# A change to a kernel

A Trainium2 kernel in raw Bass. Each change is traced through the code before it is run; then its result is given, and at the end why.

## The inputs

From the reference program:

~~~python
D_MODEL = 1024
BATCH = 1
SEQ = 128
DEPTH = 2
DEC_BATCH = 1
DEC_SEQ = 128
PAST_LEN = 128
GRID_W = 64
MIX_WIDTH = D_MODEL
HEAD_DIM = 64
ATT_WIDTH = MIX_WIDTH // 2
N_ATT_HEADS = ATT_WIDTH // HEAD_DIM
N_KV_HEADS = N_ATT_HEADS // 4
ML_WIDTH = MIX_WIDTH - ATT_WIDTH
N_ML_HEADS = 4
ML_HEAD_DIM = ML_WIDTH // N_ML_HEADS
MLSTM_CHUNK = 64
Q_BLOCK = 128
ROPE_BASE = 10000.0
N_EXPERTS = 16
N_EXPERT_GROUPS = 4
EXPERTS_PER_GROUP = N_EXPERTS // N_EXPERT_GROUPS
TOP_K = 2
D_EXPERT = 512
EPS = 1e-6
IN_WIDTHS = (ATT_WIDTH, N_KV_HEADS * HEAD_DIM, N_KV_HEADS * HEAD_DIM,
             ML_WIDTH, ML_WIDTH, ML_WIDTH, ML_WIDTH, 2 * N_ML_HEADS, 2 * N_ML_HEADS)
D_IN = sum(IN_WIDTHS)
kernel_name = 'hybrid_mlstm_gqa_grouped_moe_diffusion_step'
_drawn_inputs = setup_inputs
def setup_inputs(seed: int = 0) -> dict:
    key = jax.random.key(seed)
    ks = jax.random.split(key, 26)
    nrm = lambda k, shape, s=1.0: jax.random.normal(k, shape, jnp.float32) * s
    L = DEPTH
    return {
        'x_prompt': nrm(ks[0], (BATCH, SEQ, D_MODEL)),
        'x_sample': nrm(ks[1], (DEC_BATCH, DEC_SEQ, D_MODEL)),
        'c': nrm(ks[2], (DEC_BATCH, D_MODEL)),
        'cache_k': nrm(ks[3], (DEC_BATCH, L, PAST_LEN, N_KV_HEADS, HEAD_DIM)),
        'cache_v': nrm(ks[4], (DEC_BATCH, L, PAST_LEN, N_KV_HEADS, HEAD_DIM)),
        'state_C': nrm(ks[5], (DEC_BATCH, L, 2, N_ML_HEADS, ML_HEAD_DIM, ML_HEAD_DIM), 0.3),
        'state_n': nrm(ks[6], (DEC_BATCH, L, 2, N_ML_HEADS, ML_HEAD_DIM), 0.3),
        'state_m': nrm(ks[7], (DEC_BATCH, L, 2, N_ML_HEADS), 0.5),
        'c_ctx': nrm(ks[8], (D_MODEL,)),
        'w_mod': nrm(ks[9], (L, D_MODEL, 6 * D_MODEL), 0.5 * D_MODEL ** -0.5),
        'b_mod': nrm(ks[10], (L, 6 * D_MODEL), 0.02),
        'g_mix': 1.0 + nrm(ks[11], (L, D_MODEL), 0.1),
        'g_ffn': 1.0 + nrm(ks[12], (L, D_MODEL), 0.1),
        'w_in': nrm(ks[13], (L, D_MODEL, D_IN), D_MODEL ** -0.5),
        'b_igate': nrm(ks[14], (L, 2, N_ML_HEADS), 0.1),
        'b_fgate': jnp.linspace(3.0, 6.0, N_ML_HEADS, dtype=jnp.float32) + nrm(ks[15], (L, 2, N_ML_HEADS), 0.1),
        'g_q': 1.0 + nrm(ks[16], (L, HEAD_DIM), 0.1),
        'g_k': 1.0 + nrm(ks[17], (L, HEAD_DIM), 0.1),
        'g_mh': 1.0 + nrm(ks[18], (L, ML_WIDTH), 0.1),
        'w_out': nrm(ks[19], (L, MIX_WIDTH, D_MODEL), MIX_WIDTH ** -0.5),
        'w_router': nrm(ks[20], (D_MODEL, N_EXPERTS), D_MODEL ** -0.5),
        'b_router': nrm(ks[21], (N_EXPERTS,), 0.01),
        'w_e_gate': nrm(ks[22], (L, N_EXPERTS, D_MODEL, D_EXPERT), D_MODEL ** -0.5),
        'w_e_up': nrm(ks[23], (L, N_EXPERTS, D_MODEL, D_EXPERT), D_MODEL ** -0.5),
        'w_e_down': nrm(ks[24], (L, N_EXPERTS, D_EXPERT, D_MODEL), D_EXPERT ** -0.5),
    }
def setup_inputs(seed=0):
    import zlib
    import numpy as np
    out = dict(_drawn_inputs(seed))
    spreads = {}
    factors = {'g_q': 5.595, 'state_m': 2.681}
    for name, (base, spread) in spreads.items():
        noise = np.random.default_rng([zlib.crc32(name.encode()), seed]).standard_normal(out[name].shape)
        drawn = base * np.exp(spread * noise) if base else spread * noise
        out[name] = __import__('jax').numpy.asarray(drawn.astype(out[name].dtype))
    for name, factor in factors.items():
        out[name] = (out[name] * factor).astype(out[name].dtype)
    return out
~~~

## The kernel

This version passes the check below. Parts that the changes do not touch are left out, as marked.

~~~python
from collections import deque
from contextlib import ExitStack
import numpy as np
import concourse.bass as bass
from concourse import mybir
F32 = mybir.dt.float32
I32 = mybir.dt.int32
BF16 = mybir.dt.bfloat16
ALU = mybir.AluOpType
ACT = mybir.ActivationFunctionType
AX_X = mybir.AxisListType.X
P = 128
D = 1024
KD = D // P
DEPTH = 2
NB = 2
# ... lines 17 to 24 left out
E = 16
# ... lines 26 to 32 left out
PAIRS = E // 2
QUADS = E // 4
QW4 = 4 * SLOTS
MOD = 6 * D
MODC = MOD // P
QW = (NQ + NKV) * HD
GATE0 = 2816
NG = 16
RING = 7
BESIDE = (7, 8)
OVER = 9
SCRATCH = 2048
WB = 512
ROWS_L = MODC + KD + KD + MH + 8
A_GMIX, A_GFFN, A_GMH, A_N0 = MODC, MODC + KD, MODC + 2 * KD, MODC + 2 * KD + MH
C_ID, C_KEEP, C_COS, C_SIN, C_IOTA, C_TIE, C_SELG, C_SELR, C_END = (
# ... lines 49 to 55 stand in the diff
    out = np.zeros((P, C_END), np.float32)
    out[:, C_ID:C_ID + P] = np.eye(P)
    out[:, C_KEEP:C_KEEP + P] = t[:, None] <= t[None, :]
    out[:, C_KEEP + P:C_KEEP + 2 * P] = t[:, None] >= t[None, :]
    half = HD // 2
    freqs = (np.float32(ROPE_BASE) ** (-np.arange(0, half, 2, dtype=np.float32) / np.float32(half)))
    row = (t // GRID_W).astype(np.float32)[:, None] * freqs[None, :]
    col = (t % GRID_W).astype(np.float32)[:, None] * freqs[None, :]
    out[:, C_COS:C_COS + HD] = np.concatenate([np.cos(row), np.cos(row), np.cos(col), np.cos(col)], 1)
    out[:, C_SIN:C_SIN + HD] = np.concatenate([-np.sin(row), np.sin(row), -np.sin(col), np.sin(col)], 1)
    out[:, C_IOTA:C_IOTA + P] = t[None, :] + 1
    out[:, C_TIE:C_TIE + 16] = np.where(np.arange(4)[None, :] < np.arange(4)[:, None], np.float32(0.0),
                                        np.finfo(np.float32).tiny).reshape(1, 16)
# ... lines 69 to 91 left out
def bank_plan():
# ... lines 93 to 95 left out
    def put(key, bank, signalled=True):
        plan[key] = (bank, uses[bank], fulls[bank])
        uses[bank] += 1
        fulls[bank] += signalled
# ... lines 100 to 106 left out
    for l in range(DEPTH):
# ... lines 108 to 149 left out
        turn("nT")
        for b in range(NB):
            turn(("mlT", b))
        for sec in later_sections(l)[1:]:
            put(("modrow", *sec), 7)
            put(("modcol", *sec), 7)
        for i in range(4):
            turn(("mix", i))
        put(("shiftdot", l), 5)
        put(("ssq2", l), 6)
        for b in range(NB):
            put((("logits", b), l), 4 + b)
        turn("router")
# ... lines 163 to 168 stand in the diff
            put((("scat", i), l), 4 + i)
        for pair in range(PAIRS):
            put((("gate", pair), l), 1)
            put((("up", pair), l), 2)
            if pair % 2 == 1 and pair < PAIRS - 1:
                for i in range(4):
                    put((("gather", pair // 2 + 1, i), l), i % 2)
            put((("turn", pair), l), 3)
            put((("down", pair, 0), l), 3)
            put((("down", pair, 1), l), 2)
        for i in range(4):
            put((("y", i), l), 4 + i)
    for r in range(4):
# ... lines 182 to 189 left out
    def put(key):
        slot = order.popleft()
        plan[key] = (slot, uses.get(slot, 0), last.get(slot))
        uses[slot] = uses.get(slot, 0) + 1
        last[slot] = key
        order.append(slot)
# ... lines 196 to 220 left out
def build(nc, t):
    banks, weights = bank_plan(), weight_plan()
    with ExitStack() as ctx:
        def sem(name):
            return ctx.enter_context(nc.semaphore(name))
        def sb(name, shape, dt=F32, where=ctx):
            return where.enter_context(nc.sbuf_tensor(name, shape, dt))
# ... lines 228 to 230 left out
        ones = sb("ones", [P, P])
# ... lines 232 to 238 left out
        wr = sb("wr", [P, KD, E])
        gbc = sb("gbc", [64, DEPTH, 2])
        gqk = sb("gqk", [P, DEPTH, 2, HD])
        brt = sb("brt", [P, E])
# ... lines 243 to 256 left out
        sdot = sb("sdot", [NB, E])
# ... lines 258 to 261 left out
        keep = cst[:, C_KEEP:C_KEEP + 2 * P].rearrange("p (d t) -> p d t", d=2)
# ... lines 263 to 290 left out
        with ExitStack() as experts:
            over = sb("over", [P, KD * WB], where=experts)
            lists = sb("lists", [P, KD, TOK], where=experts)
            xe = sb("xe", [P, KD, 4 * PLACES], where=experts)
# ... lines 295 to 297 left out
            rt = sb("rt", [P, 11, 32], where=experts)
            beside = sb("beside", [P, len(BESIDE), KD * WB], where=experts)
        sq2 = xe
        h2 = lists
        htok = hT.ap().rearrange("p k t -> p (k t)").rearrange("p (b k c) -> p b k c", b=NB, k=KD)
        pick = lists[:, 0:4, :].rearrange("p k t -> p (k t)").rearrange("p (b e c) -> p b e c", b=NB, e=E)
# ... lines 304 to 307 left out
        awr = early[:, 0:(KD * NB + 1) * E]
# ... lines 309 to 316 left out
        otok = sq2[:, :, :].rearrange("p k t -> p (k t)").rearrange("p (b d) -> p b d", b=NB)
# ... lines 318 to 329 left out
        names = ("ones_set cond_exp cond_silu mod_ready square_a square_v xr_ready h_a h_v h_p gate_plus awr_ready sdot_ready log1p scan_diff scan_exp "
# ... lines 331 to 333 left out
        (ones_set, cond_exp, cond_silu, mod_ready, square_a, square_v, xr_ready, h_a, h_v, h_p, gate_plus, awr_ready, sdot_ready, log1p, scan_diff, scan_exp,
# ... lines 335 to 346 left out
        def full(eng, key):
            bank, _, n = banks[key]
            eng.wait_ge(bank_full[bank], n + 1)
            return ps[bank]
        def taken(eng, *keys):
            for key in keys:
                bank, n, _ = banks[key]
                eng.wait_ge(bank_read[bank], n + 1)
        def free(key):
            return bank_read[banks[key][0]]
        def mod_row(l, s):
            n = section_slots(l, s)
            return ring[:, weights["mod", l, s, n - 1][0], 0:n * P]
        def stepper(eng, done_steps):
            noted = [0]
            def note(ins):
                noted[0] += 1
                ins.then_inc(done_steps, 1)
            def settle():
                eng.wait_ge(done_steps, noted[0])
            def step(ins):
                note(ins)
# ... lines 369 to 375 stand in the diff
            if slot < RING:
                return ring[:, slot, :]
            return over[:, :] if slot == OVER else beside[:, slot - RING, :]
        def turned(p):
            return p % 2 if p < PAIRS - 2 else 0
        def out_rows(p):
            if p < PAIRS - 2:
                return (slice(0, 64), p % 2), (slice(64, P), 1 - p % 2)
            return ((slice(0, P), p % 2),)
        def spill_weights(k):
            return slot_space(SPILL_SLOTS[k])
        def squares_before(l, which):
            return 8 * l + 4 * which - (l > 0 and which == 1)
        def heads_of(i):
            return range(4 * (i // 2) + i % 2, 4 * (i // 2) + 4, 2) if i < 4 else range(i - 4, NQ, 2)
        def per_col(ap, width):
            return ap.unsqueeze(len(ap.shape)).broadcast_to([*ap.shape, width])
        def repeat(ap, n):
            return ap.unsqueeze(1).broadcast_to([ap.shape[0], n, *ap.shape[1:]])
        block = ctx.enter_context(nc.Block())
        @block.sync
        def _(sp):
# ... lines 398 to 459 left out
            for l in range(DEPTH):
# ... lines 461 to 496 left out
                with sp.If(largest(sp, l) > SLOTS):
# ... lines 498 to 501 left out
                    with sp.Fori(0, E) as e:
# ... lines 503 to 506 left out
                    sp.wait_ge(spill_turn[l], SPILLS * E + 1)
# ... lines 508 to 514 left out
        def _(pe):
            def begin(key):
                bank, n, _ = banks[key]
                if n > 0:
                    pe.wait_ge(bank_read[bank], n)
                return ps[bank]
            def done(key, ins):
                ins.then_inc(bank_full[banks[key][0]], 1)
# ... lines 523 to 561 left out
            def norm_sums(key, square, n, ks, first, last):
# ... lines 563 to 566 left out
                for k in ks:
                    mm = pe.matmul(bank[:, 0:TOK], ones[:, :], square[:, k, :], start=first and k == ks[0],
# ... lines 569 to 571 left out
            def norm_parts(l, b):
                key = (("ssq1part", b), l)
                bank = begin(key)
                for half in range(2):
# ... lines 576 to 579 left out
                    for j in range(4):
                        mm = pe.matmul(bank[32 * j:32 * j + 32, 0:P], ones[:, 0:32], sq[:, 4 * half + j, b * P:(b + 1) * P],
                                       start=(half == 0), stop=(half == 1))
                done(key, mm)
            def norm_total(l, b):
# ... lines 585 to 587 left out
                done(key, pe.matmul(bank[:, 0:P], ones[:, :], rstd[:, b * P:(b + 1) * P], start=True, stop=True))
# ... lines 589 to 592 left out
            def raw_logits(l, i):
# ... lines 594 to 598 left out
                for k in (2 * i, 2 * i + 1):
                    for b in range(NB):
                        q, c = 32 * (k % 4), (NB * k + b) * E
# ... lines 602 to 633 left out
            for l in range(DEPTH):
# ... lines 635 to 658 left out
                def project(g, which=range(NB), fresh=False, ks=range(KD)):
                    _, width = PROJ[g]
                    w = block_of(g, ks)[:, 0:KD * width].rearrange("p (k n) -> p k n", k=KD)
                    for b in which:
                        bank = begin(((g, b), l)) if ks[0] == 0 else ps[banks[(g, b), l][0]]
                        for k in ks:
                            if fresh:
                                ready, n = (h_v, HV_STEPS) if k % 2 else (h_a, HA_STEPS)
# ... lines 667 to 689 left out
                def gates():
# ... lines 691 to 693 left out
                    pe.wait_ge(h_a, HA_STEPS * l + 8)
                    pe.wait_ge(h_v, HV_STEPS * l + 8)
# ... lines 696 to 886 left out
                for k in range(KD):
                    mm = pe.matmul(bank[0:NB, 0:E], modc[:, l % 2, 3 * KD + k, :], wr[:, k, :], start=(k == 0), stop=(k == KD - 1))
# ... lines 889 to 915 left out
                norm_sums(("ssq2", l), sq2, squares_before(l, 1), (0,), True, False)
                norm_sums(("ssq2", l), sq2, squares_before(l, 1), (6, 7), False, True)
                raw_logits(l, 3)
                bank = begin(("router", l))
                pe.matmul(bank[:, 0:2 * E], zeros[:, :].broadcast_to([P, P]), zeros[:, :].broadcast_to([P, 2 * E]), start=True, stop=False,
                          skip_group_check=True)
                pe.wait_ge(sdot_ready, l + 1)
                for b in range(NB):
                    pe.matmul(bank[:, b * E:(b + 1) * E], ident[0:NB, b:b + 1].broadcast_to([NB, P]), sdot[:, :],
# ... lines 925 to 927 left out
                else:
                    warm((("tok", 0), l), 3)
                for b in range(NB):
                    taken(pe, (("logits", b), l))
                    mm = pe.matmul(bank[:, b * E:(b + 1) * E], lr[:, b * P:(b + 1) * P], cst[:, C_SELR:C_SELR + E],
# ... lines 933 to 935 left out
                def token_rows(i):
                    b, half = i // 2, i % 2
                    bank = begin((("tok", i), l))
                    if b == 1:
                        pe.wait_ge(h_p, HP_STEPS * l + (4, 6)[half])
                    if i != 2:
                        pe.wait_ge(h_a, HA_STEPS * l + 8 + (4, 8, None, 10)[i])
                    turned_rows = bank[:, :].rearrange("p (k q) -> p q k", k=KD)
                    for k in range(4):
                        mm = pe.transpose(turned_rows[:, 16 * k:16 * k + 16, :], h2[:, 4 * half + k, b * P:(b + 1) * P],
                                          ident.rearrange("p (q k) -> p q k", k=KD))
                    done((("tok", i), l), mm)
                if l + 1 < DEPTH:
                    section_rows(*fill, 2)
                token_rows(0)
                section_rows(*fill, section_slots(*fill) - 1)
                bank = begin(("pos", l))
# ... lines 953 to 963 stand in the diff
                warm((("scat", 0), l), 3)
                def gather(q, *which):
                    for i in which:
                        bank = begin((("gather", q, i), l))
                        for k in range(2):
                            for b in range(NB):
                                c = b * TOK + k * P
                                mm = pe.matmul(bank[:, c:c + P], htok[:, b, 2 * i + k, :],
                                               pick[:, b, 4 * q:4 * q + 4, :].rearrange("p e c -> p (e c)"), start=True, stop=True)
                        done((("gather", q, i), l), mm)
                def into_hidden(p, u):
                    key = ((("gate", "up")[u], p), l)
                    bank = begin(key)
# ... lines 977 to 1078 left out
                taken(pe, *[(("tok", i), l) for i in range(4)])
# ... lines 1080 to 1082 left out
                def spill(e, c):
                    n = SPILLS * e + c + 1
                    pe.wait_ge(spill_pick[l], n)
                    for k in range(KD):
                        for b in range(NB):
                            at = k * PLACES + b * SLOTS
                            pe.matmul(ps[0][:, at:at + SLOTS], htok[:, b, k, :], spick[:, b, :], start=True, stop=True)
# ... lines 1090 to 1119 left out
                with pe.If(limit[0] > SLOTS):
                    taken(pe, (("down", PAIRS - 1, 0), l), (("down", PAIRS - 1, 1), l))
                    with pe.Fori(0, E) as e:
# ... lines 1123 to 1133 left out
        def _(act):
            note, settle, step = stepper(act, act_step)
# ... lines 1136 to 1154 left out
            def power(dst, src, width):
                step(act.activation(dst, src, ACT.Ln, scale=1.0 / width, bias=eps[0:dst.shape[0], :]))
# ... lines 1157 to 1161 left out
            def squares_mid(l):
                for i in range(4):
                    taken(act, (("mix", i), l))
                    act.activation(sq2[:, 2 * i:2 * i + 2, :], xT[:, 2 * i:2 * i + 2, :], ACT.Square).then_inc(square_a, 1)
# ... lines 1166 to 1169 left out
            def root(key, bank, c, copies):
                step(act.activation(rstd[:, c], bank, ACT.Ln, scale=1.0 / (copies * D), bias=eps[:, :]))
# ... lines 1172 to 1178 left out
            def modulate(l, which, square, b, ks):
                for k in ks:
                    act.activation((h2 if which else hT)[:, k, b * P:(b + 1) * P], square[:, k, b * P:(b + 1) * P], ACT.Identity,
                                   scale=amp[:, l % 2, which, k, b:b + 1],
                                   bias=modc[:, l % 2, 3 * KD * which + k, b:b + 1]).then_inc(h_a, 1)
            for l in range(DEPTH):
                if l > 0:
                    act.wait_ge(state_out, 16 * STATE_OUTS * l)
                def modulate_in(b):
                    act.wait_ge(xr_ready, XR_STEPS * l + 1 + 2 * b)
                    modulate(l, 0, sq, b, (0,))
                    act.wait_ge(xr_ready, XR_STEPS * l + 2 + b)
                    modulate(l, 0, sq, b, (2, 4, 6))
# ... lines 1192 to 1198 left out
                if l == 0:
                    part_in(l, 1)
                    root_in(l, 1)
                    for s in (-1, 0):
                        section_row(0, s)
                        act.wait_ge(mod_ready, s + 2)
                        for b in range(NB):
                            act.wait_ge(xr_ready, 2 + b)
                            modulate(0, 0, sq, b, (4 * s + 4, 4 * s + 6))
# ... lines 1208 to 1223 left out
                note(act.activation(rows[:, 0, :, :].rearrange("p b t -> p (b t)"), bank[0:64, 0:TOK], ACT.Identity,
                                    bias=gbc[:, l, 0:1]))
                act.activation(rows[:, 1, :, :].rearrange("p b t -> p (b t)"), bank[0:64, TOK:2 * TOK], ACT.Identity,
                               bias=gbc[:, l, 1:2]).then_inc(free(key), 1)
                settle()
                taken(act, key)
                step(act.activation(rows[:, 2, :, :], rows[:, 1, :, :], ACT.Abs))
                step(act.activation(rows[:, 2, :, :], rows[:, 2, :, :], ACT.Exp, scale=-1.0))
                act.activation(rows[:, 2, :, :], rows[:, 2, :, :], ACT.Ln, bias=1.0).then_inc(log1p, 1)
# ... lines 1233 to 1264 left out
                def exponent(i):
# ... lines 1266 to 1268 left out
                    for j, n in enumerate(heads_of(i)):
                        width = 512 // len(heads_of(i))
                        c = j * width
                        ins = act.activation(prob[:, i * 512 + c:i * 512 + c + width], bank[:, c:c + width], ACT.Exp,
                                             bias=peaks[:, int(i < 4), n:n + 1])
# ... lines 1274 to 1302 left out
                for b in range(NB):
                    act.wait_ge(head_sum, NB * l + b + 1)
                    for h in range(MH):
                        note(act.activation(num[:, b, h, 0, 0:MD], mqT[:, b, h, :], ACT.Square, accum_out=hr[:, b, h:h + 1]))
                settle()
# ... lines 1308 to 1313 left out
                                   bank[:, 0:2 * (MD + 1)].rearrange("p (d e) -> p d e", d=2), ACT.Copy).then_inc(free(key), 1)
                for b in (1, 0):
                    key = (f"oT{b}", l)
                    bank = full(act, key)
                    act.activation(cat[:, 0:4, b * P:(b + 1) * P], bank[:, :].rearrange("p (k t) -> p k t", k=4),
                                   ACT.Copy).then_inc(free(key), 1)
                key = (("mlT", 0), l)
                bank = full(act, key)
                for h in range(MH):
                    ins = act.activation(cat[:, MH + h, 0:P], bank[:, h * P:(h + 1) * P], ACT.Copy,
                                         scale=cols[:, l, A_GMH + h:A_GMH + h + 1])
                ins.then_inc(free(key), 1)
                section_row(l, 2)
                squares_mid(l)
# ... lines 1328 to 1341 stand in the diff
                    key = (("tok", i), l)
                    bank = full(act, key)
                    act.activation(htok[:, i // 2, :, 64 * (i % 2):64 * (i % 2) + 64],
                                   bank[:, :].rearrange("p (k q) -> p k q", k=KD), ACT.Copy).then_inc(free(key), 1)
                def pick_out(q, *which):
                    for i in which:
                        key = (("gather", q, i), l)
                        bank = full(act, key)
                        act.activation(xe[:, 2 * i:2 * i + 2, :].rearrange("p k (e b s) -> p b (k e) s", e=4, b=NB),
                                       bank[:, :].rearrange("p (b n s) -> p b n s", b=NB, n=8), ACT.Copy).then_inc(free(key), 1)
                def pair(p):
                    q, a = p // 2, p % 2
                    refill = a == 1 and q + 1 < QUADS
# ... lines 1355 to 1374 left out
                for p in range(PAIRS):
                    pair(p)
                    if p == 1:
                        count = largest(act, l)
                with act.If(count > SLOTS):
                    with act.Fori(1, SPILLS * E + 1) as n:
# ... lines 1381 to 1396 left out
        def _(dve):
            note, settle, step = stepper(dve, dve_step)
            dve.memset(ones[:, :], 1.0).then_inc(ones_set, 1)
# ... lines 1400 to 1407 left out
            step(dve.tensor_scalar(conde, conde, 1.0, None, ALU.add))
            step(dve.reciprocal(conde, conde))
# ... lines 1410 to 1415 left out
            def modulation_columns(l, s):
# ... lines 1417 to 1420 left out
                dve.tensor_tensor(modc[:, l % 2, span, :].rearrange("p (g j) b -> p g j b", g=4),
                                  bank[:, 0:n * P].rearrange("p (j g r) -> p g j r", j=n, g=4)[:, :, :, 0:NB],
                                  per_col(cols[:, l, span].rearrange("p (g j) -> p g j", g=4), NB),
                                  ALU.add).then_inc(free(key), 1)
                taken(dve, key)
                if s in (0, 2):
                    which, scale, g = (0, KD, A_GMIX) if s == 0 else (1, 4 * KD, A_GFFN)
                    dve.scalar_tensor_tensor(amp[:, l % 2, which, :, :], modc[:, l % 2, scale:scale + KD, :], 1.0,
                                             per_col(cols[:, l, g:g + KD], NB), ALU.add, ALU.mult).then_inc(mod_ready, 1)
            def feature_columns(s):
# ... lines 1431 to 1433 left out
                dve.tensor_tensor(modc[:, 0, 0:2 * KD, :].rearrange("p (v g) b -> p v g b", v=2)[:, :, lo:lo + 4, :],
                                  bank[:, 0:2 * P].rearrange("p (v g r) -> p v g r", v=2, g=4)[:, :, :, 0:NB],
                                  per_col(cols[:, 0, 0:2 * KD].rearrange("p (v g) -> p v g", v=2)[:, :, lo:lo + 4], NB),
                                  ALU.add).then_inc(free(key), 1)
                taken(dve, key)
                dve.scalar_tensor_tensor(amp[:, 0, 0, lo:lo + 4, :], modc[:, 0, KD + lo:KD + lo + 4, :], 1.0,
                                         per_col(cols[:, 0, A_GMIX + lo:A_GMIX + lo + 4], NB), ALU.add, ALU.mult).then_inc(mod_ready, 1)
                dve.wait_ge(mod_ready, s + 2)
            def scaled(square, b, lo, hi):
                c = slice(b * P, (b + 1) * P)
                dve.tensor_tensor(square[:, lo:hi, c], xT[:, lo:hi, c], repeat(rstd[:, c], hi - lo), ALU.mult).then_inc(xr_ready, 1)
            def modulate(l, square, b, ks):
                for k in ks:
                    dve.tensor_scalar(hT[:, k, b * P:(b + 1) * P], square[:, k, b * P:(b + 1) * P],
                                      amp[:, l % 2, 0, k, b:b + 1], modc[:, l % 2, k, b:b + 1],
                                      ALU.mult, ALU.add).then_inc(h_v, 1)
            def normalise(l):
# ... lines 1451 to 1455 left out
                n = XR_STEPS * l
                scaled(sq, 0, 0, 2)
                scaled(sq, 0, 2, KD)
                if l == 0:
                    taken(dve, (("ssq1", 1), l))
                    scaled(sq, 1, 0, KD)
                    dve.wait_ge(xr_ready, n + 3)
                    for s in (-1, 0):
                        feature_columns(s)
                        for b in range(NB):
                            modulate(l, sq, b, (4 * s + 5, 4 * s + 7))
                    return
                dve.wait_ge(mod_ready, 2 * l + 2)
                dve.wait_ge(xr_ready, n + 2)
                modulate(l, sq, 0, (1, 3, 5, 7))
                taken(dve, (("ssq1", 1), l))
                scaled(sq, 1, 0, KD)
                dve.wait_ge(xr_ready, n + 3)
                modulate(l, sq, 1, (1, 3, 5, 7))
            def residual(l, name, gate, which=range(4)):
                for i in which:
                    key = ((name, i), l)
                    bank = full(dve, key)
                    for j in range(2):
                        for b in range(NB):
                            x = xT[:, 2 * i + j, b * P:(b + 1) * P]
                            c = j * TOK + b * P
                            ins = dve.scalar_tensor_tensor(x, bank[:, c:c + P], modc[:, l % 2, gate * KD + 2 * i + j, b:b + 1],
                                                           x, ALU.mult, ALU.add)
                    ins.then_inc(free(key), 1)
            def add_experts(l):
                for i in range(4) if l + 1 < DEPTH else (0, 1):
                    key = (("y", i), l)
                    bank = full(dve, key)
                    for j in range(4):
                        dj, c = 4 * (i % 2) + j, i // 2
                        x = xT[:, dj, c * P:(c + 1) * P]
                        ins = dve.scalar_tensor_tensor(x, bank[:, j * P:(j + 1) * P], modc[:, l % 2, 5 * KD + dj, c:c + 1], x,
                                                       ALU.mult, ALU.add)
                    ins.then_inc(free(key), 1)
            for l in range(DEPTH):
# ... lines 1497 to 1500 left out
                def section_sums(l, s, which):
                    for k in which:
# ... lines 1503 to 1505 left out
                        for b in range(NB):
# ... lines 1507 to 1511 left out
                            else:
                                ins = dve.scalar_tensor_tensor(modsum[b], w[:, k % 2, :], one, modsum[b], ALU.mult, ALU.add)
                            ins.then_inc(sum_step, 1)
                step(dve.memset(lone[:, :], 0.0))
                step(dve.memset(lone[:, 31:32], 1.0))
                section_sums(l, 1, SUM_TURNS[l][0])
                if l == 0:
                    dve.wait_ge(gate_in, 16 * GATE_LOADS)
                    dve.wait_ge(small_in, 16 * SMALL_LOADS)
                    step(dve.tensor_scalar(gqk[:, :, 0, :], gqk[:, :, 0, :], HD ** -0.5, None, ALU.mult))
                dve.wait_ge(log1p, l + 1)
                step(dve.scalar_tensor_tensor(rows[:, 1, :, :], rows[:, 1, :, :], 0.0, rows[:, 2, :, :], ALU.min, ALU.subtract))
                for b in range(NB):
                    for d in range(2):
                        q, way = slice(32 * d, 32 * d + 32), slice(None, None, 1 - 2 * d)
                        note(dve.tensor_tensor_scan(rows[q, 3, b, way], ones[q, :], rows[q, 1, b, way], 0.0,
                                                         ALU.mult, ALU.add))
                settle()
                step(dve.tensor_tensor(scans[:, :, 1, :], rows[:, 0, :, :], rows[:, 3, :, :], ALU.subtract))
                for b in range(NB):
                    for d in range(2):
                        q, way = slice(32 * d, 32 * d + 32), slice(None, None, 1 - 2 * d)
                        note(dve.tensor_tensor_scan(scans[q, b, 0, way], scans[q, b, 1, way], scans[q, b, 1, way],
                                                         m0[q, l, b:b + 1], ALU.max, ALU.max))
                settle()
                for b in range(NB):
                    dve.tensor_scalar(scans[:, b, 2, :], scans[:, b, 0, :], -1.0, m0[:, l, b:b + 1], ALU.mult, ALU.add)
                    note(dve.scalar_tensor_tensor(scans[:, b, 3, :], rows[:, 3, b, :], -1.0, scans[:, b, 0, :],
# ... lines 1540 to 1543 left out
                settle()
# ... lines 1545 to 1578 left out
                for b in range(NB):
                    dve.wait_ge(qk_sq, NB * l + b + 1)
                    ins = dve.tensor_reduce(qk_r[:, b, :], qkr[:, b, :].rearrange("p (h d) -> p h d", d=HD), AX_X, ALU.add)
                ins.then_inc(qk_ssq, 1)
                dve.wait_ge(qk_rstd, l + 1)
                for b in range(NB):
                    heads = qkr[:, b, :].rearrange("p (h d) -> p h d", d=HD)
                    note(dve.tensor_tensor(heads, qk[:, b, :].rearrange("p (h d) -> p h d", d=HD),
                                           per_col(qk_r[:, b, :], HD), ALU.mult))
                settle()
                for b in range(NB):
                    heads = qkr[:, b, :].rearrange("p (h d) -> p h d", d=HD)
                    dve.tensor_tensor(heads[:, 0:NQ, :], heads[:, 0:NQ, :], repeat(gqk[:, l, 0, :], NQ), ALU.mult)
                    ins = dve.tensor_tensor(heads[:, NQ:, :], heads[:, NQ:, :], repeat(gqk[:, l, 1, :], NKV), ALU.mult)
                    if b == 0:
                        ins.then_inc(qk_ready, 1)
                    else:
                        step(ins)
                turned = work[:, 0:QW].rearrange("p (h d) -> p h d", d=HD)
                direct = work[:, QW:2 * QW].rearrange("p (h d) -> p h d", d=HD)
                dve.tensor_tensor(direct, heads, repeat(cst[:, C_COS:C_COS + HD], NQ + NKV), ALU.mult)
                pieces = [a.rearrange("p h (r s i) -> p h r s i", r=2, s=2) for a in (turned, heads)]
                sin = cst[:, C_SIN:C_SIN + HD].rearrange("p (r s i) -> p r s i", r=2, s=2)
                for r in range(2):
                    for half in range(2):
                        ins = dve.tensor_tensor(pieces[0][:, :, r, half, :], pieces[1][:, :, r, 1 - half, :],
                                                repeat(sin[:, r, half, :], NQ + NKV), ALU.mult)
                step(ins)
                dve.tensor_tensor(heads, direct, turned, ALU.add).then_inc(qk_ready, 1)
                def open_gate(b, lo, hi):
                    dve.wait_ge(gate_plus, NB * l + b + 1)
                    note(dve.reciprocal(og[:, b, lo:hi], og[:, b, lo:hi]))
# ... lines 1611 to 1613 left out
                for b in range(NB):
                    key = (("ST", b), l)
                    bank = full(dve, key)
                    for d in range(2):
                        ins = dve.tensor_tensor(W[:, d, :, b, :], bank[:, :].rearrange("p (h t) -> p h t", h=MH),
                                                W[:, d, :, b, :], ALU.mult)
                    ins.then_inc(free(key), 1)
                def divisors(b):
                    den = num[:, b, :, :, MD]
                    step(dve.scalar_tensor_tensor(dn[:, b, :, :], den, -1.0, den, ALU.mult, ALU.max))
                    step(dve.tensor_tensor(dn[:, b, :, :], dn[:, b, :, :], qc[:, b, 2, :].rearrange("p (d h) -> p h d", d=2), ALU.max))
                    step(dve.reciprocal(dn[:, b, :, :], dn[:, b, :, :]))
                def heads_out(b):
                    both = num[:, b, :, :, 0:MD].rearrange("p h d e -> p (h d) e")
                    step(dve.tensor_tensor(both, both, per_col(dn[:, b, :, :].rearrange("p h d -> p (h d)"), MD), ALU.mult))
                    return dve.tensor_tensor(mqT[:, b, :, :], num[:, b, :, 0, 0:MD], num[:, b, :, 1, 0:MD], ALU.add)
                def joined(h):
# ... lines 1631 to 1633 left out
                    dve.tensor_tensor(num[:, 1, h, :, :].rearrange("p d e -> p (d e)"), bank[:, 0:2 * (MD + 1)],
                                      inter_s[:, h % 3, :, :].rearrange("p d e -> p (d e)"), ALU.add).then_inc(free(key), 1)
                def score_peaks(*which):
                    for i in which:
# ... lines 1638 to 1640 left out
                        dve.tensor_reduce(peaks[:, int(i < 4), few.start:few.stop:2],
                                          bank[:, :].rearrange("p (h k) -> p h k", h=len(few)),
                                          AX_X, ALU.max, negate=True).then_inc(score_max, 1)
# ... lines 1644 to 1646 left out
                def attended(b):
                    for g in range(NKV):
# ... lines 1649 to 1651 left out
                        step(dve.reciprocal(share, o[:, :, HD]))
                        dve.tensor_tensor(on[:, b, 4 * g * HD:4 * (g + 1) * HD].rearrange("p (n d) -> p n d", n=4), o[:, :, 0:HD],
                                          per_col(share, HD), ALU.mult).then_inc(free(key), 1)
# ... lines 1655 to 1678 left out
                for b in range(NB):
                    note(dve.tensor_tensor(o[b], o[b], mqT[:, b, :, :], ALU.mult))
                attended(0)
                dve.wait_ge(head_rstd, l + 1)
                settle()
                for b in range(NB):
                    dve.tensor_tensor(o[b], o[b], per_col(hr[:, b, :], MD), ALU.mult).then_inc(ml_ready, 1)
# ... lines 1686 to 1698 left out
                dve.tensor_copy(sdot[:, :], bank[0:NB, 0:E]).then_inc(free(key), 1)
# ... lines 1700 to 1702 left out
                dve.memset(awr[:, KD * NB * E:], 0.0)
                dve.tensor_tensor(awr[:, 0:KD * NB * E].rearrange("p (k b e) -> p k b e", k=KD, b=NB),
                                  per_col(amp[:, l % 2, 1, :, :], E),
                                  wr[:, :, :].unsqueeze(2).broadcast_to([P, KD, NB, E]), ALU.mult).then_inc(awr_ready, 1)
                residual(l, "mix", 2, (0, 1, 2))
                dve.wait_ge(square_a, squares_before(l, 1) + 3)
                step(dve.tensor_tensor(sq2[:, 0:2, :], sq2[:, 0:2, :], sq2[:, 2:4, :], ALU.add))
                step(dve.tensor_tensor(sq2[:, 0:2, :], sq2[:, 0:2, :], sq2[:, 4:6, :], ALU.add))
                dve.tensor_tensor(sq2[:, 0, :], sq2[:, 0, :], sq2[:, 1, :], ALU.add).then_inc(part_ready, 1)
                residual(l, "mix", 2, (3,))
                def r(i, lo=0, hi=2 * E):
                    return rt[:, i, lo:hi]
                def beb(i):
                    return r(i).rearrange("p (b e) -> p b e", b=NB)
                taken(dve, ("ssq2", l))
                for b in range(NB):
# ... lines 1719 to 1737 stand in the diff
                    mine = v.unsqueeze(3).broadcast_to([P, n, 4, 4])
                    tie = cst[:, C_TIE:C_TIE + 16].rearrange("p (i j) -> p i j", i=4)
                    step(dve.tensor_tensor(cmpa[:, 0:n], other, mine, ALU.subtract))
                    step(dve.tensor_tensor(cmpa[:, 0:n], cmpa[:, 0:n], repeat(tie, n), ALU.is_ge))
                    step(dve.tensor_reduce(dst.rearrange("p (n i) -> p n i", i=4), cmpa[:, 0:n], AX_X, ALU.add))
                ranks(r(R_T), r(R_SEL), 8)
                note(dve.tensor_scalar(r(R_IN2), r(R_T), 1.5, None, ALU.is_lt))
                step(dve.scalar_tensor_tensor(r(R_W), r(R_T), 1.5, r(R_SEL), ALU.is_lt, ALU.mult))
                step(dve.tensor_reduce(r(R_GS, 0, 8), r(R_W).rearrange("p (n i) -> p n i", i=4), AX_X, ALU.add))
# ... lines 1747 to 1767 stand in the diff
                step(dve.reciprocal(r(R_X, 6, 8), r(R_X, 6, 8)))
                dve.tensor_tensor(beb(R_G), beb(R_W), per_col(r(R_X, 6, 8), E), ALU.mult).then_inc(gates_ready, 1)
                modulation_columns(*last_section(l))
                def pair(p):
                    n = 3 * PAIRS * l
                    dve.wait_ge(silu_exp, p + (PAIRS * l + 1))
                    dve.tensor_scalar(ex[:, :], ex[:, :], 1.0, None, ALU.add).then_inc(silu_step, 1)
                    dve.wait_ge(silu_step, 3 * p + (n + 1))
                    dve.reciprocal(ex[:, :], ex[:, :]).then_inc(silu_step, 1)
                    dve.wait_ge(silu_step, 3 * p + (n + 2))
                    dve.tensor_tensor(ex[:, :], full(dve, (("gate", p), l))[:, :], ex[:, :], ALU.mult).then_inc(silu_step, 1)
                    dve.wait_ge(silu_step, 3 * p + (n + 3))
                    dve.sem_inc(free((("gate", p), l)), 1)
# ... lines 1781 to 1793 left out
                for p in range(PAIRS):
                    pair(p)
                    if p == 1:
                        count = largest(dve, l)
                def spill(e, c):
                    n = SPILLS * e + c + 1
                    dve.wait_ge(spill_turn[l], n)
                    for b in range(NB):
                        one = rt[:, R_POS, bass.ds(e + b * E, 1)].broadcast_to([P, SLOTS])
                        ins = dve.tensor_tensor(spick[:, b, :], cst[:, bass.ds(c * SLOTS + (C_IOTA + SLOTS), SLOTS)], one,
# ... lines 1804 to 1807 left out
                    for b in range(NB):
                        one = rt[:, R_G, bass.ds(e + b * E, 1)].broadcast_to([P, SLOTS])
                        ins = dve.tensor_tensor(sgate[:, b, :], spick[:, b, :], one, ALU.mult)
# ... lines 1811 to 1816 left out
                    dve.tensor_scalar(some, some, 1.0, None, ALU.add).then_inc(spill_silu[l], 1)
                    dve.wait_ge(spill_silu[l], m + 3)
                    dve.reciprocal(some, some).then_inc(spill_silu[l], 1)
# ... lines 1820 to 1829 left out
                with dve.If(count > SLOTS):
                    dve.sem_inc(spill_turn[l], 1)
                    with dve.Fori(0, E) as e:
                        with dve.Fori(0, SPILLS) as c:
                            spill(e, c)
                    dve.wait_ge(spill_turn[l], SPILLS * E + 1)
# ... lines 1836 to 1838 left out
            dve.tensor_tensor(x, x, gated[:, 4:8, :], ALU.add).then_inc(free((("y", 3), DEPTH - 1)), 1)
# ... lines 1840 to 1842 left out
        def _(pool):
# ... lines 1844 to 1870 left out
            pool.dma_start(brt[:, :], t["b_router"].partition_broadcast(P)).then_inc(small_in, 16)
            for l in range(DEPTH):
# ... lines 1873 to 1877 left out
                for d in range(2):
                    pool.wait_ge(decay_exp, 2 * l + d + 1)
                    w = W[:, d, :, :, :].rearrange("p h b t -> p (h b) t")
                    pool.tensor_tensor(w, w, repeat(keep[:, d, :], MH * NB), ALU.mult).then_inc(decay_ready, 1)
                for b in range(NB):
                    taken(pool, (("mo", b), l))
                    pool.tensor_scalar(og[:, b, :], og[:, b, :], 1.0, None, ALU.add).then_inc(gate_plus, 1)
                    if b == 0:
                        pool_keys(l)
                taken(pool, ("scanT", l), (("mk", 0), l))
                for d in range(2):
                    pool.tensor_tensor(kw[:, d, :, :], mk[:, 0, :].rearrange("p (h e) -> p h e", h=MH),
                                       per_col(qc[:, 0, 3, d * MH:(d + 1) * MH], MD), ALU.mult).then_inc(kw_ready, 1)
                for d in range(2):
                    pool.dma_start(t["new_state_m"][0, l, d, :].unsqueeze(1), mnew[32 * d:32 * d + MH, l:l + 1]).then_inc(state_out, 16)
                taken(pool, (("C", MH - 1), l))
                pool.dma_start(t["new_state_C"][0, l].rearrange("a h d e -> d (a h) e"), Cn[:, :, 0:MD]).then_inc(state_out, 16)
                taken(pool, ("nT", l))
                pool.dma_start(t["new_state_n"][0, l].rearrange("a h c -> (a h) c"), nst[:, :]).then_inc(state_out, 16)
                pool.wait_ge(state_out, 16 * STATE_OUTS * (l + 1))
                pool.wait_ge(mod_ready, 2 * l + 3)
                pool.wait_ge(xr_ready, XR_STEPS * l + 5)
                for k in range(6):
                    pool.tensor_scalar(h2[:, k, P:2 * P], sq2[:, k, P:2 * P], amp[:, l % 2, 1, k, 1:2],
                                       modc[:, l % 2, 3 * KD + k, 1:2], ALU.mult, ALU.add).then_inc(h_p, 1)
                    if k == 3:
                        pool.wait_ge(xr_ready, XR_STEPS * l + 6)
                pool.wait_ge(gates_ready, l + 1)
                pool.wait_ge(pick_ready, 2 * l + 2)
                full(pool, (("tok", 3), l))
                pool.tensor_tensor(gpick[:, :, 0, :].rearrange("p q (e c) -> p q e c", e=4),
                                   pick[:, 0, :, :].rearrange("p (q e) c -> p q e c", e=4),
                                   per_col(rt[:, R_G, 0:E].rearrange("p (q e) -> p q e", e=4), SLOTS), ALU.mult)
                for h in range(2):
                    one = pick[:, 1, :, :].rearrange("p (q h e) c -> p q h e c", h=2, e=2)[:, :, 1 - h]
                    g = rt[:, R_G, E:2 * E].rearrange("p (q h e) -> p q h e", h=2, e=2)[:, :, 1 - h]
                    ins = pool.tensor_tensor(gpick[:, :, 1, h * PLACES:(h + 1) * PLACES].rearrange("p q (e c) -> p q e c", e=2),
                                             one, per_col(g, SLOTS), ALU.mult)
                ins.then_inc(gpick_ready, 1)
                if l + 1 < DEPTH:
                    full(pool, (("y", 3), l))
                    layer_loads(l + 1)
            pool.wait_ge(gated_ready, 1)
            x = xT[:, 0:4, P:2 * P]
            pool.tensor_tensor(x, x, gated[:, 0:4, :], ALU.add).then_inc(free((("y", 2), DEPTH - 1)), 1)
# ... lines 1923 to 1943 left out
~~~

## The check

Each version is built for the chip and then run in the instruction-level simulator with its race detector on. The run must end, and the outputs must be finite and agree with the reference within bounds. A version can fail by a data race, a semaphore race, a deadlock, NaN or inf, wrong values, a read of memory that it has not written, or a refusal by the build. The simulator fills memory that was never written with NaN and refuses most reads of bytes that still belong to an earlier tile.

## Change 1, to the kernel above

~~~diff
--- before.py
+++ after.py
@@ -49,7 +49,7 @@
     0, 128, 384, 448, 512, 640, 656, 784, 800)
 SPILLS = P // SLOTS - 1
 ROW_LOADS, GATE_LOADS, SMALL_LOADS, LAYER_LOADS, STATE_OUTS = 5, 7, 6, 3, 4
-XR_STEPS, HA_STEPS, HV_STEPS, HP_STEPS = 6, 18, 8, 6
+XR_STEPS, HA_STEPS, HV_STEPS, HP_STEPS = 7, 18, 8, 6
 R_LOG, R_E, R_SEL, R_T, R_IN2, R_W, R_GS, R_MASK, R_G, R_POS, R_X = range(11)
 def shape_constants():
     t = np.arange(P)
@@ -163,6 +163,7 @@
         for i in range(4):
             turn(("tok", i))
         put(("pos", l), 6)
+        put(("count", l), 5)
         for i, bank in enumerate((0, 3, 1, 2)):
             put((("gather", 0, i), l), bank)
         for i in range(4):
@@ -369,7 +370,7 @@
                 settle()
             return note, settle, step
         def largest(eng, l):
-            taken(eng, ("pos", l))
+            taken(eng, ("count", l))
             return eng.value_load(count_i[0:1, l:l + 1], min_val=0, max_val=TOK)
         SPILL_SLOTS = (*BESIDE, OVER)
         def slot_space(slot):
@@ -953,11 +954,12 @@
                 pe.wait_ge(mask_ready, l + 1)
                 m = [rt[:, R_MASK, b * E:(b + 1) * E] for b in range(NB)]
                 pe.matmul(bank[:, 0:E], keep[:, 0, :], m[0], start=True, stop=True)
-                pe.matmul(bank[:, E:2 * E], keep[:, 0, :], m[1], start=True, stop=True)
-                for b in range(NB):
-                    mm = pe.matmul(bank[:, (2 + b) * E:(3 + b) * E], ones[:, :], m[b], start=True, stop=True)
-                done(("pos", l), mm)
+                done(("pos", l), pe.matmul(bank[:, E:2 * E], keep[:, 0, :], m[1], start=True, stop=True))
                 token_rows(2)
+                bank = begin(("count", l))
+                for b in range(NB):
+                    mm = pe.matmul(bank[:, b * E:(b + 1) * E], ones[:, :], m[b], start=True, stop=True)
+                done(("count", l), mm)
                 token_rows(1)
                 token_rows(3)
                 section_columns(*fill)
@@ -1328,14 +1330,17 @@
                 root_mid(l)
                 act.wait_ge(mod_ready, 2 * l + 3)
                 act.wait_ge(xr_ready, XR_STEPS * l + 4)
+                modulate(l, 1, sq2, 0, (0,))
                 act.wait_ge(logit_max, l + 1)
                 bank = full(act, ("router", l))
                 for b in range(NB):
                     ins = act.activation(rt[:, R_E, b * E:(b + 1) * E], bank[:, b * E:(b + 1) * E], ACT.Exp,
-                                         bias=rt[:, R_X, b:b + 1])
+                                         bias=rt[:, R_X, b:b + 1], accum_out=rt[:, R_X, 4 + b:5 + b])
                 ins.then_inc(logit_exp, 1)
-                modulate(l, 1, sq2, 0, range(KD))
-                act.wait_ge(xr_ready, XR_STEPS * l + 6)
+                modulate(l, 1, sq2, 0, range(1, 4))
+                act.wait_ge(xr_ready, XR_STEPS * l + 5)
+                modulate(l, 1, sq2, 0, range(4, KD))
+                act.wait_ge(xr_ready, XR_STEPS * l + 7)
                 modulate(l, 1, sq2, 1, (6, 7))
                 section_row(*last_section(l))
                 for i in (2, 1, 3):
@@ -1719,19 +1724,19 @@
                     key = (("logits", b), l)
                     bank, c = full(dve, key), slice(b * P, (b + 1) * P)
                     dve.tensor_tensor(lr[:, c], bank[:, 0:P], rstd[:, c], ALU.mult).then_inc(free(key), 1)
-                scaled(sq2, 0, 0, KD)
-                scaled(sq2, 1, 0, 4)
+                scaled(sq2, 0, 0, 4)
                 key = ("router", l)
                 bank = full(dve, key)
                 dve.tensor_reduce(r(R_X, 0, 2), bank[:, 0:2 * E].rearrange("p (b e) -> p b e", b=NB), AX_X, ALU.max,
                                   negate=True).then_inc(logit_max, 1)
-                scaled(sq2, 1, 4, KD)
+                scaled(sq2, 0, 4, KD)
+                scaled(sq2, 1, 0, 4)
                 dve.wait_ge(logit_exp, l + 1)
                 dve.sem_inc(free(key), 1)
-                step(dve.tensor_reduce(r(R_X, 4, 6), beb(R_E), AX_X, ALU.add))
-                step(dve.reciprocal(r(R_X, 4, 6), r(R_X, 4, 6)))
-                step(dve.tensor_tensor(beb(R_E), beb(R_E), per_col(r(R_X, 4, 6), E), ALU.mult))
-                step(dve.tensor_tensor(beb(R_SEL), beb(R_E), repeat(brt[:, :], NB), ALU.add))
+                for b in range(NB):
+                    note(dve.scalar_tensor_tensor(r(R_SEL, b * E, (b + 1) * E), brt[:, :], r(R_X, 4 + b, 5 + b),
+                                                  r(R_E, b * E, (b + 1) * E), ALU.mult, ALU.add))
+                settle()
                 def ranks(dst, src, n):
                     v = src.rearrange("p (n i) -> p n i", i=4)
                     other = v.unsqueeze(2).broadcast_to([P, n, 4, 4])
@@ -1747,21 +1752,25 @@
                 ranks(r(R_GS, 8, 16), r(R_GS, 0, 8), 2)
                 dve.scalar_tensor_tensor(r(R_MASK).rearrange("p (n i) -> p n i", i=4), per_col(r(R_GS, 8, 16), 4), 0.5,
                                          r(R_IN2).rearrange("p (n i) -> p n i", i=4), ALU.is_lt, ALU.mult).then_inc(mask_ready, 1)
+                scaled(sq2, 1, 4, KD)
                 dve.wait_ge(mask_ready, l + 1)
-                key = (("tok", 0), l)
-                bank = full(dve, key)
-                dve.tensor_copy(htok[:, 0, :, 0:64], bank[:, :].rearrange("p (k q) -> p k q", k=KD)).then_inc(free(key), 1)
                 key = ("pos", l)
                 bank = full(dve, key)
-                step(dve.scalar_tensor_tensor(r(R_POS), bank[:, 0:2 * E], 0.0, r(R_MASK), ALU.add, ALU.mult))
+                ins = dve.scalar_tensor_tensor(r(R_POS), bank[:, 0:2 * E], 0.0, r(R_MASK), ALU.add, ALU.mult)
+                ins.then_inc(free(key), 1)
+                taken(dve, key)
                 def chosen(lo, hi):
                     iota = cst[:, C_IOTA:C_IOTA + SLOTS].unsqueeze(1).unsqueeze(1).broadcast_to([P, NB, hi - lo, SLOTS])
                     return dve.tensor_tensor(pick[:, :, lo:hi, :], iota, per_col(beb(R_POS)[:, :, lo:hi], SLOTS), ALU.is_equal)
                 full(dve, (("tok", 2), l))
                 chosen(0, 4).then_inc(pick_ready, 1)
+                key = (("tok", 0), l)
+                bank = full(dve, key)
+                dve.tensor_copy(htok[:, 0, :, 0:64], bank[:, :].rearrange("p (k q) -> p k q", k=KD)).then_inc(free(key), 1)
                 chosen(4, E).then_inc(pick_ready, 1)
-                key = ("pos", l)
-                step(dve.tensor_reduce(r(R_X, 8, 9), bank[:, 2 * E:4 * E], AX_X, ALU.max))
+                key = ("count", l)
+                bank = full(dve, key)
+                step(dve.tensor_reduce(r(R_X, 8, 9), bank[:, 0:2 * E], AX_X, ALU.max))
                 dve.tensor_copy(count_i[:, l:l + 1], r(R_X, 8, 9)).then_inc(free(key), 1)
                 step(dve.tensor_tensor(r(R_W), r(R_E), r(R_MASK), ALU.mult))
                 step(dve.tensor_reduce(r(R_X, 6, 8), beb(R_W), AX_X, ALU.add))
~~~

### Trace

1. The diff, hunk by hunk.
 - Constants: `XR_STEPS` goes from 6 to 7. It scales waits on `xr_ready`.
 - `bank_plan`: a new key `("count", l)` on bank 5, after the `tok` and `pos` entries.
 - `largest`: waits for `("count", l)` to be taken, in place of `("pos", l)`.
 - PE: `pos` shrinks to two matmuls in bank 6. The two `ones` matmuls go to bank 5, columns 0 to 2E, after `token_rows(2)`.
 - ACT: `modulate(l, 1, sq2, 0, ...)` is cut into k = 0, 1–3 and 4–7. The Exp gains `accum_out=rt[:, R_X, 4+b:5+b]`. Waits on `xr_ready` become `+4`, `+5`, `+7`.
 - DVE, first part: `scaled` on `sq2` is cut into four calls. The softmax division goes, and `R_SEL` becomes `brt * sum + e`.
 - DVE, second part: the last `scaled` moves behind the mask, `pos` is freed earlier, the `tok 0` copy moves behind `chosen(0, 4)`, and the count comes from bank 5.
 - Pool: no hunk.

2. Count of `xr_ready` per layer. `scaled` ends in `.then_inc(xr_ready, 1)`. In `normalise` the calls are `scaled(sq, 0, 0, 2)`, `scaled(sq, 0, 2, KD)`, `scaled(sq, 1, 0, KD)`, which give +1, +2, +3. In the FFN part the order is now:
 - +4: `scaled(sq2, 0, 0, 4)`
 - +5: `scaled(sq2, 0, 4, KD)`
 - +6: `scaled(sq2, 1, 0, 4)`
 - +7: `scaled(sq2, 1, 4, KD)`
 The total is 7 and agrees with `XR_STEPS`. For layer 1 the base is 7, so the `normalise` waits `n + 2`, `n + 3` still name 9 and 10.

3. ACT's waits against that list. `+4` covers b = 0, k 0–3, and `modulate` of k = 0 and then 1–3 reads just those. `+5` comes before k 4–7 of b = 0. `+7` comes before `modulate(l, 1, sq2, 1, (6, 7))`. All three match. `h_a` still rises by 8 and then 2 in the same order, so PE's `18l + 8 + (4, 8, None, 10)` stays valid.

4. Does the other reader of `sq2` match too? Pool prints:
 `pool.wait_ge(xr_ready, XR_STEPS * l + 5)`
 then for k in 0..5 it reads `sq2[:, k, P:2 * P]`, with `if k == 3: pool.wait_ge(xr_ready, XR_STEPS * l + 6)`. Columns `P:2 * P` are b = 1.
 - Old list: +4 was all of b = 0, +5 was b = 1 k 0–3, +6 was b = 1 k 4–7. The two Pool waits fitted it.
 - New list: +5 is b = 0 k 4–7. It says nothing of b = 1.
 In layer 0 Pool passes at `xr_ready` = 5, then reads `sq2[:, 0, 128:256]`. The writer of those bytes is `scaled(sq2, 1, 0, 4)`, whose increment makes the value 6. It is issued after the one that made it 5.

5. Can another wait order the two? The Pool waits just before are `state_out` (its own DMAs) and `mod_ready, 2 * l + 3`. The latter counts `amp` writes in `modulation_columns`/`feature_columns`, from DVE work that does not include this `scaled`. So nothing holds Pool until step 6 of the list. The Trainium skill (architecture overview) says engines run in parallel and meet only through semaphores, and that unsynchronised concurrent access is a hazard. The read of k = 0..3 and the in-place write of the same columns are unordered.

6. The second Pool wait, before k = 4: it now passes at 6, which is b = 1 k 0–3. Pool then reads `sq2[:, 4, 128:256]` and k = 5. Their writer, `scaled(sq2, 1, 4, KD)`, now stands after the mask instruction, and so after the wait on `logit_exp` and all of `ranks`. Pool would usually read the old squared values there, far ahead of the write. Again no edge runs from the write to the read, so this is a second unordered pair, with wrong `h2` as its result.

7. PE side of the count. Bank 5 takes `shiftdot`, `logits 1`, `count`, then `scat 1`. The logits bank is freed by the DVE's `lr` product, before the mask. Whether `turn` ever hands out bank 5 is in left-out lines, so that order of uses cannot be checked here. If it does not, `begin(("count", l))` waits only on earlier reads. Each matmul with `start=True` clears the bits of its bank × quadrants, but these two groups are single matmuls on disjoint columns, so nothing accumulates over a cleared bit.

8. DVE order around the lists. `pick` lies over `h2` k 0–3. `chosen(0, 4)` writes columns 0–127 (h2 k = 0, b = 0) and 512–639 (k = 2, b = 0), read by `token_rows(0)`. It waits on `full(tok 2)`, and PE issues tok 0 before tok 2. The Trainium skill states that matmuls start and complete in program order, so tok 0 has finished. `chosen(4, E)` writes the b = 1 columns too, which tok 2 has finished reading. This closes.

9. Could the new order deadlock? DVE waits for `pos`, `tok 2`, `tok 0`, `count`. PE issues tok 0, pos, tok 2, count. Tok 2 needs `h_p` at `6l + 4`, which Pool reaches after k = 3 without waiting for +7. ACT's `+7` needs the `scaled` behind the mask, which needs only `logit_exp`, incremented earlier on ACT. No cycle appears in the printed lines.

10. Router arithmetic. `R_SEL = brt * sum + e` is the old value times a positive per-token factor, so the ranks and group comparisons keep their order. `R_W = e * mask` divided by its sum is also unchanged in ratio. The scalar `r(R_X, 4 + b, 5 + b)` is written by ACT's accumulator before the second Exp's `logit_exp`, and ScalarE is strict FIFO. The column does not overlap bias columns 0–1. All operands are a `[P, 1]` scalar or SBUF tensors starting at partition 0.

11. `largest`: it waits for the read of bank 5 by `tensor_copy(count_i...)`, whose `then_inc(free(key), 1)` uses the same new key. The count range, columns 0 to 2E, matches the two matmuls.

12. Weighing. The renumbering of `xr_ready` was carried into ACT but not into Pool, whose `+5` and `+6` now name one step too early. Both pairs lack an order on every schedule, and the k 0–3 pair is met first, in layer 0. Wrong values in `h2` would follow, but the race detector sees the overlapping access to `sq2` earlier. The forecast is a data race on `sq2`, between Pool's b = 1 modulate and the DVE's `scaled`.

Verdict before the run: it fails with a data race (chance of passing: 3 in 100).

### Result

The version failed with a data race.

~~~text
RaceCondition: Single-core race (core 0)
READ(xe) without proper synchronization with prior op WRITE(xe) which is DVE instruction #183, but this READ is only synchronized with DVE instructions through #182.
Prior Instruction I-5124 : DVE TensorTensor out=[dt.float32@xe_set+128:[[2048, 128], [256, 4], [1, 128]]] in=[dt.float32@xT_set+128:[[2048, 128], [256, 4], [1, 128]], dt.float32@rstd_set+128:[[256, 128], [0, 4], [1, 128]]] op=AluOpType.mult  update:S[xr_ready]++1
Current Instruction I-6032 :  PL TensorScalarPtr wait:S[xr_ready]>=5 out=[dt.float32@lists_set+128:[[2048, 128], [1, 128]]] in=[dt.float32@xe_set+128:[[2048, 128], [1, 128]], dt.float32@amp_set+17:[[64, 128], [1, 1]], dt.float32@modc_set+49:[[192, 128], [1, 1]]] op0=AluOpType.mult reverse0=False op1=AluOpType.add reverse1=False apply_transpose=False is_tensor_scalar_addr=False is_scalar_tensor_tensor=False is_tensor_tensor_scan=False negate_second_output=False  update:S[h_p]++1
~~~

## Trying a fix

Steps 4 and 6 found this fault. In the message Pool I-6032 waits for `xr_ready>=5` and reads `xe` (`sq2`) at +128; DVE I-5124, instruction #183, is unordered, since 5 covers only #182. Both Pool waits need the new counts, 6 and 7.

~~~diff
--- before.py
+++ after.py
@@ -1906,10 +1906,10 @@
                 pool.wait_ge(state_out, 16 * STATE_OUTS * (l + 1))
                 pool.wait_ge(mod_ready, 2 * l + 3)
-                pool.wait_ge(xr_ready, XR_STEPS * l + 5)
+                pool.wait_ge(xr_ready, XR_STEPS * l + 6)
                 for k in range(6):
                     pool.tensor_scalar(h2[:, k, P:2 * P], sq2[:, k, P:2 * P], amp[:, l % 2, 1, k, 1:2],
                                        modc[:, l % 2, 3 * KD + k, 1:2], ALU.mult, ALU.add).then_inc(h_p, 1)
                     if k == 3:
-                        pool.wait_ge(xr_ready, XR_STEPS * l + 6)
+                        pool.wait_ge(xr_ready, XR_STEPS * l + 7)
                 pool.wait_ge(gates_ready, l + 1)
                 pool.wait_ge(pick_ready, 2 * l + 2)
~~~

Count 6 covers `scaled(sq2, 1, 0, 4)` and count 7 covers `scaled(sq2, 1, 4, KD)`, which are the writers of what Pool reads. The fourth `h_p` increment precedes the wait for 7, so `token_rows(2)` is not held by it, and the DVE reaches 7 before it waits for `pos`; no cycle appears. What remains is the bank 5 order, which rests on left-out `turn` lines and likely holds, and a second race that the first one hid. Chance of passing: 88 in 100.

The patched version passed the check.

The run confirms that counts 6 and 7 pass the simulator in both layers; the patched version was not run on a chip. The patch cures the fault: each Pool read now follows the increment of its own writer, with no more order than the reads need. No part of the change is given up. The two new waits were not tested apart, and the forecast's remark on the `turn` lines was a guess at left-out code.

## Why change 1 failed

The rule that decides the case comes from the code: a wait for a count covers only the increments up to that count. Before the change, +5 was `scaled(sq2, 1, 0, 4)` and +6 was `scaled(sq2, 1, 4, KD)`, so the same Pool lines were safe.

On a chip. The Trainium skill's architecture overview says that engines run in parallel and meet only through semaphores, so a chip can read stale squares too. Its actual outputs were not run.

The trace in hindsight. Step 4 decided it, with the right pair and layer.

Step 5 is false in "in-place write of the same columns": `scaled` reads `xT` and `rstd` and overwrites `sq2`. The unordered pair stands regardless.

Step 6 named a second pair, k = 4 and 5 against `scaled(sq2, 1, 4, KD)`. The message does not name it, and it was not run by itself. The patched version orders it with `+ 7`.

Step 7 rested on left-out lines about `turn` and bank 5. The pass of the patched version, which keeps the `count` bank, the reordered copies and the new `R_SEL`, settles the doubts of steps 7 to 11 for the simulator.

Step 11 is false in "the read of bank 5 by `tensor_copy(count_i...)`": the `tensor_reduce` into `r(R_X, 8, 9)` reads bank 5, and the copy reads that result and signals the bank. The reduce is settled by `step` first, so the signal still comes after the read.

To carry over. When a change splits or reorders calls that increment a counting semaphore, list for each value the bytes it now stands for and recheck every engine's wait on that semaphore, including engines the diff does not touch.
